# A change to a kernel

A Trainium2 kernel in Tile for eight cores. Each change is traced through the code before it is run; then its result is given, and at the end why.

## The inputs

From the reference program:

~~~python
D_MODEL = 1024
BATCH = 1
SEQ = 512
DEPTH = 1
HEAD_DIM = 64
RWKV_WIDTH = D_MODEL // 2
MOBA_WIDTH = D_MODEL - RWKV_WIDTH
RWKV_HEADS = RWKV_WIDTH // HEAD_DIM
MOBA_HEADS = MOBA_WIDTH // HEAD_DIM
DECAY_RANK = 32
AAA_RANK = 32
GATE_RANK = 96
GN_EPS = 64e-5
L2_EPS = 1e-12
MOBA_BLOCK = 256
MOBA_TOPK = 3
Q_CHUNK = 128
N_GROUPS = 4
EXPERTS_PER_GROUP = 8
D_EXPERT = 256
EXPERT_TOPK = 2
LN_EPS = 1e-5
DEEPNORM_ALPHA = float((2 * DEPTH) ** 0.25)
DEEPNORM_BETA = float((8 * DEPTH) ** -0.25)
NEG_INF = -1e30
RWKV_SPLITS = (RWKV_WIDTH, RWKV_WIDTH, RWKV_WIDTH, DECAY_RANK, AAA_RANK, GATE_RANK)
MOBA_SPLITS = (MOBA_WIDTH, MOBA_WIDTH, MOBA_WIDTH)
RWKV_COLS = sum(RWKV_SPLITS)
IN_COLS = RWKV_COLS + sum(MOBA_SPLITS)
kernel_name = "rwkv7_moba_hier_moe_deepnorm"
_drawn_inputs = setup_float32
def setup_float32(seed: int = 0) -> dict:
    key = jax.random.key(0)
    ks = jax.random.split(key, 32)
    f32 = jnp.float32
    D = D_MODEL
    nrm = lambda k, shape, s: jax.random.normal(k, shape, f32) * s
    return {
        "x": nrm(ks[0], (BATCH, SEQ, D), 1.0),
        "w_in": nrm(ks[1], (D, IN_COLS), D ** -0.5),
        "mu_shift": jax.random.uniform(ks[2], (RWKV_COLS,), f32),
        "w0": nrm(ks[3], (RWKV_WIDTH,), 0.5),
        "w_lora_up": nrm(ks[4], (DECAY_RANK, RWKV_WIDTH), 0.1 * DECAY_RANK ** -0.5),
        "a0": nrm(ks[5], (RWKV_WIDTH,), 0.1),
        "a_lora_up": nrm(ks[6], (AAA_RANK, RWKV_WIDTH), 0.1 * AAA_RANK ** -0.5),
        "g_lora_up": nrm(ks[7], (GATE_RANK, RWKV_WIDTH), GATE_RANK ** -0.5),
        "k_k": 0.85 + nrm(ks[8], (RWKV_WIDTH,), 0.05),
        "k_a": 1.0 + nrm(ks[9], (RWKV_WIDTH,), 0.05),
        "r_k": nrm(ks[10], (RWKV_HEADS, HEAD_DIM), 0.1),
        "gn_w": 1.0 + nrm(ks[11], (RWKV_WIDTH,), 0.01),
        "gn_b": nrm(ks[12], (RWKV_WIDTH,), 0.01),
        "w_out": nrm(ks[13], (D, D), DEEPNORM_BETA * D ** -0.5),
        "ln1_g": 1.0 + nrm(ks[14], (D,), 0.01),
        "ln1_b": nrm(ks[15], (D,), 0.01),
        "w_group": nrm(ks[16], (D, N_GROUPS), D ** -0.5),
        "b_group": nrm(ks[17], (N_GROUPS,), 0.01),
        "w_expert": nrm(ks[18], (D, N_GROUPS * EXPERTS_PER_GROUP), D ** -0.5),
        "b_expert": nrm(ks[19], (N_GROUPS * EXPERTS_PER_GROUP,), 0.01),
        "w1_exp": nrm(ks[20], (N_GROUPS, EXPERTS_PER_GROUP, D, D_EXPERT), D ** -0.5),
        "w3_exp": nrm(ks[21], (N_GROUPS, EXPERTS_PER_GROUP, D, D_EXPERT), D ** -0.5),
        "w2_exp": nrm(ks[22], (N_GROUPS, EXPERTS_PER_GROUP, D_EXPERT, D), DEEPNORM_BETA * D_EXPERT ** -0.5),
        "ln2_g": 1.0 + nrm(ks[23], (D,), 0.01),
        "ln2_b": nrm(ks[24], (D,), 0.01),
    }
def setup_float32(seed=0):
    import zlib
    import numpy as np
    out = dict(_drawn_inputs(seed))
    spreads = {}
    factors = {'w_lora_up': 8.0,
     'a0': 3.434,
     'a_lora_up': 4.569,
     'k_k': 8.0,
     'k_a': 3.345,
     'gn_w': 8.0,
     'gn_b': 8.0,
     'ln1_g': 3.723,
     'ln1_b': 3.895,
     'b_group': 8.0,
     'b_expert': 6.824,
     'ln2_g': 5.815,
     'ln2_b': 5.697}
    for name, (base, spread) in spreads.items():
        noise = np.random.default_rng([zlib.crc32(name.encode()), seed]).standard_normal(out[name].shape)
        drawn = base * np.exp(spread * noise) if base else spread * noise
        out[name] = __import__('jax').numpy.asarray(drawn.astype(out[name].dtype))
    for name, factor in factors.items():
        out[name] = (out[name] * factor).astype(out[name].dtype)
    return out
def setup_inputs():
    return {k: jnp.asarray(v).astype(jnp.bfloat16) for k, v in setup_float32(0).items()}
~~~

## The kernel

This version passes the check below. Parts that the changes do not touch are left out, as marked.

~~~python
import contextlib
import math
import ml_dtypes
import numpy as np
import concourse.bass as bass
import concourse.tile as tile
from concourse import mybir
F32 = mybir.dt.float32
BF = mybir.dt.bfloat16
ACT = mybir.ActivationFunctionType
ALU = mybir.AluOpType
AX = mybir.AxisListType
GROUPS = [list(range(8))]
ALPHA = float(2 ** 0.25)
CDEC = 0.5 * math.exp(-0.5)
CAP = 64
def input_shard_spec():
    ax = ("core_a", "core_b", "hbm")
    return {
        "w0": (ax,), "a0": (ax,), "k_k": (ax,), "k_a": (ax,),
        "gn_w": (ax,), "gn_b": (ax,), "r_k": (ax, None),
        "w_lora_up": (None, ax), "a_lora_up": (None, ax), "g_lora_up": (None, ax),
        "w1_exp": (("core_a", "core_b"), "hbm", None, None),
        "w3_exp": (("core_a", "core_b"), "hbm", None, None),
        "w2_exp": (("core_a", "core_b"), "hbm", None, None),
    }
# ... lines 27 to 69 left out
    def pack(d, dt):
        off, arrs, o = {}, [], 0
        for k, v in d.items():
            v = np.asarray(v, np.float32)
            off[k] = (o, v.shape[1])
            o += v.shape[1]
            arrs.append(v)
        return np.concatenate(arrs, 1).astype(dt), off
# ... lines 78 to 81 left out
def kernel(tc: tile.TileContext, ins: dict, outs: list) -> None:
# ... lines 83 to 95 left out
    mm = nc.tensor.matmul
    V, S, G = nc.vector, nc.scalar, nc.gpsimd
    with tc.sbuf_pool(name="sp", bufs=1) as sp, contextlib.ExitStack() as es:
        ph1 = tc.sbuf_pool(name="sb1", bufs=1)
        sb = ph1.__enter__()
        pools = [tc.psum_pool(name="psa", bufs=3), tc.psum_pool(name="psb", bufs=2), tc.psum_pool(name="pse", bufs=2), tc.psum_pool(name="psc", bufs=1)]
        pa_, pb_, pe_, pc_ = [p.__enter__() for p in pools]
        def mkps(pool, nm):
            return lambda shape=(128, 512), dt=F32: pool.tile(list(shape), dt, name=nm, tag=nm)
        ps, psf, psq, pst = mkps(pa_, "ps"), mkps(pb_, "pf"), mkps(pe_, "pq"), mkps(pc_, "pt")
        pid = nc.sync.partition_id()
        XS = sb.tile([128, 4, 1024], BF, name="XS")
        IDB = sp.tile([128, 128], BF, name="IDB")
        CB = sp.tile([128, ba.shape[1]], BF, name="CB")
        IO = sp.tile([128, CAP * 16], BF, name="IO")
        CE = sp.tile([128, ea.shape[1]], F32, name="CE")
        CF = sp.tile([128, fa.shape[1]], F32, name="CF")
        W = sb.tile([128, 8, 544], BF, name="W")
# ... lines 114 to 120 left out
        PV = sb.tile([32, 128], BF, name="PV")
        J_WA, J_R, J_K, J_V, J_W0, J_A0, J_KK, J_KA, _ = range(9)
        V.memset(PV[:], 0.0)
        wu = sb.tile([128, 512], BF, name="wu")
        V.memset(wu[:], 0.0)
        wa = sb.tile([1, 8], F32, name="wa")
        V.memset(wa[:], 0.0)
        WLb = sb.tile([64, 64], BF, name="WLb")
        PV2 = sb.tile([32, 128], BF, name="PV2")
# ... lines 130 to 133 left out
        S.dma_start(out=PV[6:7, 0:64], in_=ins["k_k"][:].unsqueeze(0))
        S.dma_start(out=PV[7:8, 0:64], in_=ins["k_a"][:].unsqueeze(0))
        S.activation(wa[:], wa[:], ACT.Exp)
        S.dma_start(out=W[:, :, 0:64], in_=wv[:, :, 1536:1600])
        WL = sb.tile([128, 64], F32, name="WL")
        WG = sb.tile([96, 64], F32, name="WG")
        Ka = sb.tile([68, 512], BF, name="Ka")
        Qa = sb.tile([68, 512], BF, name="Qa")
        GNW = sb.tile([128, 64], F32, name="GNW")
        GNB = sb.tile([128, 64], F32, name="GNB")
        XO = sp.tile([128, 512], BF, name="XO")
        WO = sp.tile([128, 8, 1024], BF, name="WO")
        LNP = sp.tile([2, 4, 512], BF, name="LNP")
        WR = sp.tile([128, 8, 36], F32, name="WR")
        BR = sp.tile([1, 36], F32, name="BR")
        W1 = [sp.tile([128, 8, 256], BF, name=f"W1_{e}") for e in range(4)]
        W3 = [sp.tile([128, 8, 256], BF, name=f"W3_{e}") for e in range(4)]
        W2 = [sp.tile([128, 2, 1024], BF, name=f"W2_{e}") for e in range(4)]
        def small_loads():
            G.dma_start(out=PV[0:1, 0:64], in_=mu[1536:1600].unsqueeze(0))
            for r, nme in ((4, "w0"), (5, "a0")):
                G.dma_start(out=PV[r:r + 1, 0:64], in_=ins[nme][:].unsqueeze(0))
            G.dma_start(out=WLb[0:32, :], in_=ins["w_lora_up"][:, :])
            G.dma_start(out=WLb[32:64, :], in_=ins["a_lora_up"][:, :])
            G.dma_start(out=PV2[0:1, 0:64], in_=ins["r_k"][:, :])
            G.dma_start(out=PV2[1:2, 0:96], in_=mu[1600:1696].unsqueeze(0))
            G.dma_start(out=WG[:], in_=ins["g_lora_up"][:, :])
            G.dma_start(out=GNW[:], in_=ins["gn_w"][:].partition_broadcast(128))
            G.dma_start(out=GNB[:], in_=ins["gn_b"][:].partition_broadcast(128))
        def router_loads():
            G.dma_start(out=WR[:, :, 0:4], in_=ins["w_group"].rearrange("(k p) c -> p k c", p=128))
            G.dma_start(out=WR[:, :, 4:36], in_=ins["w_expert"].rearrange("(k p) c -> p k c", p=128))
            G.dma_start(out=BR[:, 0:4], in_=ins["b_group"][:].unsqueeze(0))
            G.dma_start(out=BR[:, 4:36], in_=ins["b_expert"][:].unsqueeze(0))
        nc.sync.dma_start(out=PV[1:4, 0:64], in_=mu[0:1536].rearrange("(a b) -> a b", a=3)[:, bass.ds(pid * 64, 64)])
        nc.sync.dma_start(out=W[:, :, 160:224], in_=wv[:, :, bass.ds(pid * 64 + 512, 64)])
# ... lines 170 to 190 left out
        def late_loads():
            for e in range(4):
                nc.sync.dma_start(out=W2[e][:], in_=ins["w2_exp"][0, e].rearrange("(k p) d -> p k d", p=128))
        halves = [slice(0, 64), slice(64, 128)]
        HP = [(i, a) for i in range(4) for a in range(2)]
        ENG = mybir.EngineType
        ms1 = tc.manual_schedule(engines={ENG.PE, ENG.Activation, ENG.DVE, ENG.Pool})
        ms1.__enter__()
        xT = sb.tile([128, 8, 576], BF, name="xT")
        DP = sb.tile([128, 4, 65], F32, name="DP")
        mh = sp.tile([128, 4], F32, name="mh")
        V.memset(xT[:, :, 0:1], 0.0)
        V.memset(DP[:, :, 0:1], 1.0)
        V.memset(mh[:], -0.5)
        pw = ps()
        for _ in range(9):
            mm(pw[:], wu[:, 0:128], wu[:], start=True, stop=True)
        small_loads()
        for i in range(4):
            tp = (ps if i < 3 else psq)((128, 8, 128), BF)
            for k in range(8):
                nc.tensor.transpose(tp[:, k, :], XS[:, i, k * 128:(k + 1) * 128], idb)
            V.tensor_copy(xT[:, 0:5, 1 + i * 128:129 + i * 128], tp[:, 0:5, :])
            S.copy(xT[:, 5:8, 1 + i * 128:129 + i * 128], tp[:, 5:8, :])
        def par_proj(c0):
            t = ps((128, 4, 65))
            for k in range(8):
                for a in range(2):
                    rhs = xT[:, k, a * 64:a * 64 + 512].rearrange("p (i c) -> p i c", c=128)[:, :, 0:65]
                    mm(t[a * 64:(a + 1) * 64, :, :], W[:, k, c0:c0 + 64], rhs, start=(k == 0), stop=(k == 7))
            return t
        def mix_a(p, j, name):
            t = sb.tile([128, 4, 64], F32, name=name)
            S.activation(t[:], p[:, :, 1:65], ACT.Identity, scale=col(OM, j))
            return t
        def mix_b(t, p, j):
            V.scalar_tensor_tensor(t[:], p[:, :, 0:64], col(PT, j), t[:], op0=ALU.mult, op1=ALU.add)
        col = lambda t, j, n=128: t[0:n, j:j + 1]
        PT = sb.tile([128, 32], F32, name="PT")
        OM = sb.tile([128, 32], F32, name="OM")
        PH = sb.tile([128, 32], F32, name="PH")
        OH = sb.tile([128, 32], F32, name="OH")
        V.tensor_copy(PV[0:8, 64:128], PV[0:8, 0:64])
        pt = psf((128, 32), BF)
        nc.tensor.transpose(pt[:], PV[:], idb[0:32, 0:32])
        V.tensor_copy(PT[:], pt[:])
        V.tensor_scalar(OM[:], PT[:], -1.0, 1.0, op0=ALU.mult, op1=ALU.add)
        V.tensor_scalar(PH[:], PT[:], 0.5, None, op0=ALU.mult)
        V.tensor_scalar(OH[:], PT[:], -0.5, 1.0, op0=ALU.mult, op1=ALU.add)
        for a in range(2):
            V.tensor_copy(WL[halves[a], :], WLb[:])
        pA = par_proj(0)
        pk = par_proj(160)
        LA = mix_a(pA, J_WA, "LA")
        mix_b(LA, pA, J_WA)
        LT = sb.tile([128, 4, 64], F32, name="LT")
# ... lines 247 to 249 left out
        mix_b(kx, pk, J_K)
        za = [psf((128, 4, 64)), psf((128, 4, 64))]
        for q in range(2):
            for a in range(2):
# ... lines 254 to 257 left out
        tz = sb.tile([128, 256], F32, name="tz")
        ta = sb.tile([128, 4, 64], F32, name="ta")
        S.activation(tz[:], za[0][:], ACT.Tanh, bias=col(PH, J_W0), scale=0.5)
        V.tensor_scalar(tz[:], tz[:], 1.0, None, op0=ALU.add)
        sq = sb.tile([128, 4, 64], F32, name="sq")
        S.activation(sq[:], kx[:], ACT.Square, scale=col(PT, J_KK))
        S.activation(ta[:], za[1][:], ACT.Tanh, bias=col(PH, J_A0), scale=0.5)
        Lc = sb.tile([128, 256], F32, name="Lc")
        V.tensor_tensor_scan(Lc[:], cb("rst"), tz[:], 0.0, op0=ALU.mult, op1=ALU.add)
        na = sb.tile([128, 4, 64], F32, name="na")
        kt = sb.tile([128, 4, 64], F32, name="kt")
        bb = sb.tile([128, 4, 64], F32, name="bb")
        KP = sb.tile([128, 4, 64], F32, name="KP")
        G.tensor_scalar(na[:], ta[:], -0.5, -0.5, op0=ALU.mult, op1=ALU.add)
        G.tensor_tensor(bb[:], kx[:], na[:], op=ALU.mult)
        G.tensor_scalar(kt[:], ta[:], col(PH, J_KA), col(OH, J_KA), op0=ALU.mult, op1=ALU.add)
        G.tensor_tensor(KP[:], kx[:], kt[:], op=ALU.mult)
        GD = sb.tile([96, 512], F32, name="GD")
        GA = sb.tile([128, 4, 64], F32, name="GA")
        GB = sb.tile([128, 4, 64], F32, name="GB")
        rk = sb.tile([128, 4, 64], F32, name="rk")
        bs = sb.tile([128, 4], F32, name="bs")
        PT2 = sb.tile([128, 2], F32, name="PT2")
        OM2 = sb.tile([128, 1], F32, name="OM2")
        Yh = sp.tile([128, 8, 2, 64], BF, name="Yh")
        Vm = sb.tile([128, 4, 64], BF, name="Vm")
        VV = sb.tile([128, 4, 64], F32, name="VV")
        t_ = {}
        def qk_mm(h):
            if h == 0:
                t_["c"] = psq()
            for k in (2 * h, 2 * h + 1):
                mm(t_["c"][:], W[:, k, 352:480], xT[:, k, 1:513], start=(k == 0), stop=(k == 7))
        def qk_ev():
            S.activation(Qa[0:64, :], t_["c"][0:64, :], ACT.Copy, scale=0.125)
            S.copy(Ka[0:64, :], t_["c"][64:128, :])
        def vm_mm(h):
            if h == 0:
                t_["vm"] = psq((128, 4, 64))
            for i in (h,):
                for k in range(8):
                    mm(t_["vm"][:, i, :], xT[:, k, 1 + i * 128:129 + i * 128], W[:, k, 480:544], start=(k == 0), stop=(k == 7))
        def vm_ev():
            S.copy(Vm[:], t_["vm"][:])
        def gd_mm(h):
            if h == 0:
                t_["gd"] = psq()
            for k in (2 * h, 2 * h + 1):
                mm(t_["gd"][0:96, :], W[:, k, 64:160], xT[:, k, 1:513], start=(k == 0), stop=(k == 7))
        def par2():
            V.tensor_copy(PV2[0:1, 64:128], PV2[0:1, 0:64])
            p = psf((128, 32), BF)
            nc.tensor.transpose(p[:], PV2[:], idb[0:32, 0:32])
            V.tensor_copy(PT2[:], p[:, 0:2])
            V.tensor_scalar(OM2[:], PT2[:, 1:2], -1.0, 1.0, op0=ALU.mult, op1=ALU.add)
        def gd_a():
            S.activation(GD[:], t_["gd"][0:96, :], ACT.Identity, scale=OM2[0:96, :])
        def gd_b():
            V.scalar_tensor_tensor(GD[:, 1:512], t_["gd"][0:96, 0:511], PT2[0:96, 1:2], GD[:, 1:512], op0=ALU.mult, op1=ALU.add)
        def gd_c():
            S.activation(GD[:], GD[:], ACT.Tanh, scale=0.5)
            G.tensor_scalar(GD[:], GD[:], 0.5, 0.5, op0=ALU.mult, op1=ALU.add)
        def score(i):
            n = (i + 1) * 128
            sc = t_["sc", i] = psq()
            mm(sc[:, 0:n], Qa[:, i * 128:(i + 1) * 128], Ka[:, 0:n], start=True, stop=False)
            mm(sc[:, i * 128:n], idb, cb("cm"), start=False, stop=True)
        def rmax(i):
            n = (i + 1) * 128
            mx = t_["mx", i] = sb.tile([128, 1], F32, name=f"mx{i}")
            V.reduce_max(mx[:], t_["sc", i][:, 0:n], axis=AX.X)
            V.tensor_scalar(mx[:], mx[:], -1.0, None, op0=ALU.mult)
        def expo(i):
            n = (i + 1) * 128
            Pp = t_["P", i] = sb.tile([128, 512], BF, name=f"Pp{i}")
            sm = t_["sm", i] = sb.tile([128, 1], F32, name=f"sm{i}")
            S.activation(Pp[:, 0:n], t_["sc", i][:, 0:n], ACT.Exp, bias=t_["mx", i][:], accum_out=sm[:])
        def rscale(i):
            n = (i + 1) * 128
            Pp, sm = t_["P", i], t_["sm", i]
            V.reciprocal(sm[:], sm[:])
            G.tensor_scalar(Pp[:, 0:n], Pp[:, 0:n], sm[:], 0.0, op0=ALU.mult, op1=ALU.add)
        def flip(i):
            tp = t_["tp", i] = psq((128, 4, 128), BF)
            for j in range(i + 1):
                nc.tensor.transpose(tp[:, j, :], t_["P", i][:, j * 128:(j + 1) * 128], idb)
        def pcopy(i):
            Pq = t_["Pq", i] = sb.tile([128, 4, 128], BF, name=f"Pq{i}")
            S.copy(Pq[:, 0:i + 1, :], t_["tp", i][:, 0:i + 1, :])
        def pv_mm(i):
            ty = t_["ty", i] = psq((128, 2, 64))
            for j in range(i + 1):
                mm(ty[64:128, :, :], Vm[:, j, :], t_["Pq", i][:, j, :], start=(j == 0), stop=(j == i))
        def put(i):
            ty = t_["ty", i]
            yo = sb.tile([128, 2, 64], F32, name=f"yo{i}")
            S.copy(yo[64:128], ty[64:128])
            G.tensor_copy(Yh[64:128, 2 * i:2 * i + 2, 0, :], yo[64:128])
            G.tensor_tensor(Yh[64:128, 2 * i:2 * i + 2, 1, :], yo[64:128], Yh[64:128, 2 * i:2 * i + 2, 0, :], op=ALU.subtract)
        def gate_pg():
            t_["g"] = psf((128, 4, 64))
            for i in range(4):
                mm(t_["g"][:, i, :], GD[:, i * 128:(i + 1) * 128], WG[:], start=True, stop=True)
        def gate_pb():
            t_["b"] = psf((128, 4))
            for i, a in HP:
                hs = halves[a]
                mm(t_["b"][hs, i:i + 1], rk[hs, i, :], PT2[hs, 0:1], start=True, stop=True)
        def gate_bs():
            S.copy(bs[:], t_["b"][:])
        def gate_ga():
            V.tensor_tensor(GA[:], t_["g"][:], GNW[:].unsqueeze(1).to_broadcast([128, 4, 64]), op=ALU.mult)
        def gate_gb():
            for i in range(4):
                S.activation(GB[:, i, :], VV[:, i, :], ACT.Copy, scale=bs[:, i:i + 1])
            G.tensor_tensor(GB[:], GB[:], GNB[:].unsqueeze(1).to_broadcast([128, 4, 64]), op=ALU.add)
        def gate_gc():
            V.tensor_tensor(GB[:], GB[:], t_["g"][:], op=ALU.mult)
        rr = mix_a(pr, J_R, "rr")
        n2 = ps((128, 4))
        for i, a in HP:
            hs = halves[a]
            mm(n2[hs, i:i + 1], sq[hs, i, :], ce("ones")[hs, 0:1], start=True, stop=True)
        qk_mm(0)
        qk_mm(1)
        DI = sb.tile([128, 4, 64], F32, name="DI")
        Lv = Lc[:].rearrange("p (i c) -> p i c", c=64)
        S.activation(DP[:, :, 1:65], Lv, ACT.Exp, scale=-CDEC)
        S.activation(DI[:], Lv, ACT.Exp, scale=CDEC)
        rn = sb.tile([128, 4], F32, name="rn")
        V.tensor_scalar(rn[:], n2[:], 1e-24, None, op0=ALU.max)
        V.reciprocal(rn[:], rn[:])
        dg = sb.tile([128, 4, 64], F32, name="dg")
        id24 = ce("id2").unsqueeze(1).to_broadcast([128, 4, 64])
        V.tensor_tensor(dg[:], id24, rn[:].unsqueeze(2).to_broadcast([128, 4, 64]), op=ALU.mult)
        nb = ps((128, 4, 64))
        for a in range(2):
            hs = halves[a]
            mm(nb[hs, :, :], ce("ones")[hs, :], dg[hs, :, :], start=True, stop=True)
        RA = sb.tile([128, 4, 2, 64], F32, name="RA")
        KB = sb.tile([128, 4, 2, 64], F32, name="KB")
        V.scalar_tensor_tensor(RA[:, :, 1, :], kx[:], col(PT, J_KK), DP[:, :, 0:64], op0=ALU.mult, op1=ALU.mult)
        V.scalar_tensor_tensor(bb[:], bb[:], col(PT, J_KK), DI[:], op0=ALU.mult, op1=ALU.mult)
        V.tensor_tensor(KB[:, :, 1, :], bb[:], nb[:], op=ALU.mult)
        qk_mm(2)
        vv = mix_a(pv, J_V, "vv")
        DS = sb.tile([128, 4], F32, name="DS")
        for a in range(2):
            S.copy(DS[halves[1 - a], :], DP[halves[a], :, 64])
        MLT = cb("mlt").unsqueeze(1).to_broadcast([128, 4, 64])
        MLE = cb("mle").unsqueeze(1).to_broadcast([128, 4, 64])
        mLb = cb("mL").unsqueeze(1).to_broadcast([128, 4, 64])
        pNt = ps((128, 4, 64))
        pN = ps((128, 4, 64))
        for i, a in HP:
            mm(pNt[halves[a], i, :], KB[halves[a], i, 1, :], RA[halves[a], i, 1, :], start=True, stop=True)
        for i, a in HP:
            mm(pN[halves[a], i, :], RA[halves[a], i, 1, :], KB[halves[a], i, 1, :], start=True, stop=True)
        mix_b(rr, pr, J_R)
        P = sb.tile([128, 4, 64], BF, name="P0")
        PTt = sb.tile([128, 4, 64], BF, name="PT0")
        NT = sb.tile([128, 4, 64], F32, name="NT")
        TB = sb.tile([128, 4, 64], BF, name="TB0")
        V.tensor_tensor(PTt[:], pNt[:], MLT, op=ALU.mult)
        V.tensor_tensor(P[:], pN[:], mLb, op=ALU.mult)
        V.tensor_tensor(NT[:], pNt[:], MLT, op=ALU.mult)
        G.tensor_tensor(TB[:], NT[:], id24, op=ALU.add)
        G.tensor_tensor(rk[:], rr[:], KP[:], op=ALU.mult)
        router_loads()
        qk_mm(3)
        qk_ev()
        V.tensor_tensor(KB[:, :, 0, :], KP[:], DI[:], op=ALU.mult)
        V.tensor_tensor(RA[:, :, 0, :], rr[:], DP[:, :, 1:65], op=ALU.mult)
        NA = sb.tile([128, 4, 64], F32, name="NA")
        MRB = sb.tile([128, 4, 64], F32, name="MRB")
        MRK = sb.tile([128, 4, 64], F32, name="MRK")
        KT = sb.tile([128, 4, 2, 64], F32, name="KT")
        RH = sb.tile([128, 4, 2, 64], F32, name="RH")
        st_ = {}
        def tr_v():
            st_["v"] = psf((128, 4, 64))
            for i, a in HP:
                mm(st_["v"][halves[a], i, :], vv[halves[a], i, :], ce("id2")[halves[a], :], start=True, stop=True)
        def tr_v2():
            S.copy(VV[:], st_["v"][:])
        def tr(src, j, dst, e):
            def f():
                st_[dst] = psf((128, 4, 64))
                for i, a in HP:
                    mm(st_[dst][halves[a], i, :], src[halves[a], i, j, :], ce("id2")[halves[a], :], start=True, stop=True)
            return f
        def mat(nm, kj, rj):
            def f():
                st_[nm] = psf((128, 4, 64))
                for i, a in HP:
                    mm(st_[nm][halves[a], i, :], KB[halves[a], i, kj, :], RA[halves[a], i, rj, :], start=True, stop=True)
            return f
        def zrhs():
            st_["z"] = psf((128, 4, 64))
            for i, a in HP:
                mm(st_["z"][halves[a], i, :], NA[halves[a], i, :], VV[halves[a], i, :], start=True, stop=True)
        def ev(fn):
            return fn
        pT = pst((128, 4, 64))
        def t_init():
            for a in range(2):
                hs = halves[a]
                mm(pT[hs, :, :], ce("id2")[hs, :], NT[hs, :, :], start=True, stop=False, skip_group_check=True)
                mm(pT[hs, :, :], IDB[hs, hs], IDB[hs, hs].unsqueeze(1).to_broadcast([64, 4, 64]), start=False, stop=False, skip_group_check=True)
        def powers(lv, P, PTt):
            p1t = ps((128, 4, 64)) if lv < 5 else None
            p1 = ps((128, 4, 64))
            if lv < 5:
                for i, a in HP:
                    mm(p1t[halves[a], i, :], P[halves[a], i, :], PTt[halves[a], i, :], start=True, stop=True)
            for i, a in HP:
                mm(p1[halves[a], i, :], PTt[halves[a], i, :], P[halves[a], i, :], start=True, stop=True)
            Pn = sb.tile([128, 4, 64], BF, name=f"P{lv}")
            PTn = sb.tile([128, 4, 64], BF, name=f"PT{lv}") if lv < 5 else None
            if lv < 5:
                V.tensor_copy(PTn[:], p1t[:])
            S.copy(Pn[:], p1[:])
            return Pn, PTn
        def grow(lv, Pl, TB):
            for i, a in HP:
                mm(pT[halves[a], i, :], Pl[halves[a], i, :], TB[halves[a], i, :], start=False, stop=(lv == 5), skip_group_check=True)
            if lv < 5:
                TBn = sb.tile([128, 4, 64], BF, name=f"TB{lv}")
                S.copy(TBn[:], pT[:])
                return TBn
        P1, PT1 = powers(1, P, PTt)
        t_init()
        mix_b(vv, pv, J_V)
        vm_mm(0)
        P2, PT2_ = powers(2, P1, PT1)
        TB = grow(1, P1, TB)
        vm_mm(1)
        mat("na", 0, 1)()
        P3, PT3 = powers(3, P2, PT2_)
        TB = grow(2, P2, TB)
        V.tensor_tensor(NA[:], st_["na"][:], MLT, op=ALU.mult)
        tr_v()
        tr_v2()
# ... lines 501 to 504 left out
        TB = grow(3, P3, TB)
        zrhs()
        tr(RA, 1, "k", 0)()
        S.copy(RH[:, :, 1, :], st_["z"][:])
        score(3)
        P5, _ = powers(5, P4, PT4)
        V.tensor_copy(RH[:, :, 0, :], st_["k"][:])
        TB = grow(4, P4, TB)
        tr(KB, 1, "kb", 0)()
        rmax(3)
        gd_mm(0)
        grow(5, P5, TB)
        expo(3)
        rscale(3)
        TT = sb.tile([128, 4, 64], F32, name="TT")
        S.copy(TT[:, 0:2], pT[:, 0:2])
        V.tensor_copy(TT[:, 2:4], pT[:, 2:4])
        V.tensor_copy(KT[:, :, 1, :], st_["kb"][:])
        tr(KB, 0, "kk", 0)()
        S.copy(KT[:, :, 0, :], st_["kk"][:])
        XX = sb.tile([128, 4, 2, 64], F32, name="XX")
        pxs = [ps((128, 2, 2, 64)), ps((128, 2, 2, 64))]
        for i, a in HP:
            mm(pxs[i // 2][halves[a], i % 2, :, :], TT[halves[a], i, :], RH[halves[a], i, :, :], start=True, stop=True)
        S.copy(XX[:, 0:2], pxs[0][:])
        V.tensor_copy(XX[:, 2:4], pxs[1][:])
        par2()
        gd_mm(1)
        mat("rb", 1, 0)()
        GT = sb.tile([128, 4, 64], F32, name="GT")
        QT = sb.tile([128, 4, 64], F32, name="QT")
        HH = sb.tile([128, 4, 64], F32, name="HH")
        for b in range(2):
            ph_ = ps((128, 2, 64))
            pg = ps((128, 2, 64))
            for j in range(2):
                i = 2 * b + j
                for a in range(2):
                    mm(pg[halves[a], j, :], XX[halves[a], i, 0, :], KT[halves[a], i, 1, :], start=True, stop=True)
            for j in range(2):
                i = 2 * b + j
                for a in range(2):
                    hs, ho = halves[a], halves[1 - a]
                    mm(ph_[ho, j, :], KT[hs, i, 0, :], VV[hs, i, :], start=True, stop=False)
                    mm(ph_[ho, j, :], KT[hs, i, 1, :], XX[hs, i, 1, :], start=False, stop=True)
            bl = slice(2 * b, 2 * b + 2)
            if b == 1:
                gd_mm(2)
            V.tensor_tensor(GT[:, bl], pg[:], id24[:, bl], op=ALU.add)
            V.tensor_tensor(HH[:, bl], ph_[:], DS[:, bl].unsqueeze(2).to_broadcast([128, 2, 64]), op=ALU.mult)
        Ss = [None, HH[halves[1], 0, :]] + [None] * 6
        def step(c):
            i, a = c // 2, c % 2
            hs, ho = halves[a], halves[1 - a]
            nx = sb.tile([128, 64], F32, name=f"S{c + 1}")
            pc = ps((128, 64))
            mm(pc[ho, :], GT[hs, i, :], Ss[c], start=True, stop=True)
            V.scalar_tensor_tensor(nx[ho, :], pc[ho, :], DS[ho, i:i + 1], HH[ho, i, :], op0=ALU.mult, op1=ALU.add)
            Ss[c + 1] = nx[ho, :]
        py = pst((128, 4, 64))
        def py_b(i):
            for a in range(2):
                hs = halves[a]
                c = 2 * i + a
                mm(py[hs, i, :], MRK[hs, i, :], VV[hs, i, :], start=True, stop=False)
                mm(py[hs, i, :], MRB[hs, i, :], XX[hs, i, 1, :], start=False, stop=(c == 0))
                if c > 0:
                    mm(py[hs, i, :], QT[hs, i, :], Ss[c], start=False, stop=True)
        mvs, rss, ycs, tys = {}, {}, {}, {}
        def gn_a(i):
            st = sb.tile([128, 6], F32, name=f"st{i}")
            mv = mvs[i] = sb.tile([128, 2], F32, name=f"mv{i}")
            rs = rss[i] = sb.tile([128, 1], F32, name=f"rs{i}")
            yc = ycs[i] = sb.tile([128, 64], F32, name=f"yc{i}")
            V.bn_stats(st[:], py[:, i, :])
            V.bn_aggr(mv[:], st[:])
            V.tensor_scalar(rs[:], mv[:, 1:2], 64e-5, None, op0=ALU.add)
            G.tensor_tensor(rs[:], rs[:], mh[:, 0:1], op=ALU.pow)
            V.scalar_tensor_tensor(yc[:], py[:, i, :], mv[:, 0:1], GA[:, i, :], op0=ALU.subtract, op1=ALU.mult)
        def gn_b(i):
            V.scalar_tensor_tensor(ycs[i][:], ycs[i][:], rss[i][:], GB[:, i, :], op0=ALU.mult, op1=ALU.add)
            ty = tys[i] = ps((64, 2, 64))
            nc.tensor.transpose(ty[:].rearrange("p a c -> p (a c)"), ycs[i][:], ce("id"))
        def gn_c(i):
            S.copy(Yh[0:64, 2 * i:2 * i + 2, 0, :], tys[i][:])
            V.tensor_tensor(Yh[0:64, 2 * i:2 * i + 2, 1, :], tys[i][:], Yh[0:64, 2 * i:2 * i + 2, 0, :], op=ALU.subtract)
        step(1)
        V.tensor_tensor(MRB[:], st_["rb"][:], MLE, op=ALU.mult)
        gd_mm(3)
        gd_a()
        step(2)
        gd_b()
        gd_c()
        mat("rk", 0, 0)()
        step(3)
        score(2)
        V.tensor_tensor(MRK[:], st_["rk"][:], MLE, op=ALU.mult)
        rmax(2)
        expo(2)
        rscale(2)
        pq = psf((128, 4, 64))
        for i, a in HP:
            mm(pq[halves[a], i, :], XX[halves[a], i, 0, :], MRB[halves[a], i, :], start=True, stop=True)
        step(4)
        V.tensor_tensor(QT[:], pq[:], RA[:, :, 0, :], op=ALU.add)
        flip(3)
        pcopy(3)
        step(5)
        gate_pb()
        gate_bs()
        gate_gb()
        score(1)
        rmax(1)
        expo(1)
        rscale(1)
        pv_mm(3)
        step(6)
        gate_pg()
        gate_ga()
        flip(2)
        put(3)
        pcopy(2)
        gate_gc()
        score(0)
        py_b(0)
        gn_a(0)
        rmax(0)
        expo(0)
        py_b(1)
        gn_a(1)
        pv_mm(2)
        rscale(0)
        flip(1)
        pcopy(1)
        put(2)
        py_b(2)
        gn_a(2)
        gn_b(0)
        gn_c(0)
        flip(0)
        pcopy(0)
        pv_mm(1)
        py_b(3)
        gn_a(3)
        gn_b(1)
        put(1)
        gn_c(1)
        pv_mm(0)
        gn_b(2)
        put(0)
        gn_c(2)
        gn_b(3)
        gn_c(3)
        ms1.__exit__(None, None, None)
        for p in reversed(pools):
            p.__exit__(None, None, None)
        ph1.__exit__(None, None, None)
        ps = mkps(es.enter_context(tc.psum_pool(name="psd", bufs=8, reuse_waits="tile")), "pd")
        late_loads()
        sb = es.enter_context(tc.sbuf_pool(name="sb2", bufs=1, reuse_waits="tile"))
        Yr = sp.tile([128, 8, 2, 64], BF, name="Yr")
        Yhf = Yh[:].rearrange("p s b c -> p s (b c)")
        Yrf = Yr[:].rearrange("p s b c -> p s (b c)")
        with tc.collective(replica_groups=GROUPS, shared_outs=[Yrf], sems=1) as cc:
# ... lines 669 to 672 left out
        for j in range(4):
            pl = ps()
            mm(pl[:], cb("s1" if j < 2 else "s2")[0:2, :], LNP[:, j, :], start=True, stop=True)
            t = sb.tile([128, 512], F32, name=f"ln{j}")
            S.copy(t[:], pl[:])
            lnt.append(t)
        po = ps()
        for r in range(8):
            for b in range(2):
# ... lines 682 to 684 left out
        def ln_stats(src, jm, nm):
            st = sb.tile([128, 6], F32, name=nm + "st")
            mv = sb.tile([128, 2], F32, name=nm + "mv")
            m2 = sb.tile([128, 1], F32, name=nm + "m2")
            V.bn_stats(st[:], src)
            V.bn_aggr(mv[:], st[:])
            V.scalar_tensor_tensor(mv[:, 1:2], mv[:, 0:1], mv[:, 0:1], mv[:, 1:2], op0=ALU.mult, op1=ALU.add)
            pj = ps()
            mm(pj[:, 0:2], jm, mv[:], start=True, stop=True)
            ms = sb.tile([128, 2], F32, name=nm + "ms")
            V.tensor_copy(ms[:], pj[:, 0:2])
            V.tensor_tensor(m2[:], ms[:, 0:1], ms[:, 0:1], op=ALU.mult)
            V.scalar_tensor_tensor(m2[:], ms[:, 1:2], 1e-5, m2[:], op0=ALU.add, op1=ALU.subtract)
            G.tensor_tensor(m2[:], m2[:], mh[:, 0:1], op=ALU.pow)
            return ms, m2
        h0 = sb.tile([128, 512], F32, name="h0")
        V.scalar_tensor_tensor(h0[:], XO[:], ALPHA, po[:], op0=ALU.mult, op1=ALU.add)
        ms, rstd = ln_stats(h0[:], cf("j1"), "l1")
        V.tensor_scalar(h0[:], h0[:], ms[:, 0:1], rstd[:], op0=ALU.subtract, op1=ALU.mult)
        V.tensor_tensor(h0[:], h0[:], lnt[0][:], op=ALU.mult)
        hb = sb.tile([128, 512], BF, name="hb")
        hf = sb.tile([128, 512], F32, name="hf")
        V.tensor_tensor(hb[:], h0[:], lnt[1][:], op=ALU.add)
        V.tensor_tensor(hf[:], h0[:], lnt[1][:], op=ALU.add)
        HG = sb.tile([128, 8, 512], BF, name="HG")
        with tc.collective(replica_groups=GROUPS, shared_outs=[HG[:]], sems=1) as cc:
# ... lines 711 to 713 left out
        hT = sb.tile([128, 4, 2, 64], F32, name="hT")
        pt_ = ps((128, 4, 2, 64))
        for q in range(4):
            nc.tensor.transpose(pt_[:, q, :, :].rearrange("p a c -> p (a c)"), hf[:, q * 128:(q + 1) * 128], ce("id"))
        V.tensor_copy(hT[:], pt_[:])
        plg = ps()
        mm(plg[0:64, 0:36], ce("ones")[0:1, :], BR[:], start=True, stop=False)
        for q in range(4):
            for h in range(2):
                mm(plg[0:64, 0:36], hT[:, q, h, :], WR[:, h * 4 + q, :], start=False, stop=(q == 3 and h == 1))
        lg = sb.tile([64, 36], F32, name="lg")
        V.tensor_copy(lg[:], plg[0:64, 0:36])
        t8 = lambda nme, n=1: sb.tile([64, n], F32, name=nme)
        gm, gs, oh, ge = t8("gm"), t8("gs"), t8("oh", 4), t8("ge", 4)
        V.reduce_max(gm[:], lg[:, 0:4], axis=AX.X)
        V.tensor_scalar(oh[:], lg[:, 0:4], gm[:], 1e30, op0=ALU.is_equal, op1=ALU.mult)
        V.tensor_scalar(oh[:], oh[:], -1e30, None, op0=ALU.add)
        eg = t8("eg", 32)
        V.tensor_tensor(eg[:].rearrange("p (g e) -> p g e", g=4), lg[:, 4:36].rearrange("p (g e) -> p g e", g=4),
                        oh[:].unsqueeze(2).to_broadcast([64, 4, 8]), op=ALU.add)
        m8 = t8("m8", 8)
        V.max(m8[:], eg[:])
        G.tensor_scalar(gm[:], gm[:], -1.0, 0.0, op0=ALU.mult, op1=ALU.add)
        S.activation(ge[:], lg[:, 0:4], ACT.Exp, bias=gm[:], accum_out=gs[:])
        nm1 = t8("nm1")
# ... lines 739 to 741 left out
        S.activation(ex[:], eg[:], ACT.Exp, bias=nm1[:])
        V.scalar_tensor_tensor(gs[:], e2[:], 1.0, gs[:], op0=ALU.add, op1=ALU.mult)
        V.reciprocal(gs[:], gs[:])
        V.tensor_scalar(eg[:], eg[:], m8[:, 1:2], gs[:], op0=ALU.is_ge, op1=ALU.mult)
        gt = t8("gt", 32)
        V.tensor_tensor(gt[:], ex[:], eg[:], op=ALU.mult)
        GR = sb.tile([128, 4, 4], F32, name="GR")
# ... lines 749 to 753 left out
        mk = sb.tile([128, 16], BF, name="mk")
        GRf = GR[:].rearrange("p i e -> p (i e)")
        V.tensor_scalar(mk[:], GRf, 0.0, None, op0=ALU.is_gt)
        pps = ps()
        mm(pps[:, 0:16], cb("su"), mk[:], start=True, stop=False)
        for i in range(3):
            rhs = mk[:, i * 4:i * 4 + 4].unsqueeze(1).to_broadcast([128, 3 - i, 4])
            mm(pps[:, (i + 1) * 4:16].rearrange("p (i e) -> p i e", e=4), cb("on"), rhs, start=False, stop=(i == 2))
        tp1 = sb.tile([128, 16], BF, name="tp1")
        V.scalar_tensor_tensor(tp1[:], pps[:, 0:16], 1.0, mk[:], op0=ALU.add, op1=ALU.mult)
        Gh = sb.tile([128, 16], BF, name="Gh")
        V.tensor_scalar(Gh[:], GRf, 0.5, None, op0=ALU.mult)
        SE = sb.tile([128, CAP, 16], BF, name="SE")
        SG = sb.tile([128, CAP, 16], BF, name="SG")
        iov = IO[:].rearrange("p (s m) -> p s m", m=16)
        V.tensor_tensor(SE[:], iov, tp1[:].unsqueeze(1).to_broadcast([128, CAP, 16]), op=ALU.is_equal)
        V.tensor_tensor(SG[:], SE[:], Gh[:].unsqueeze(1).to_broadcast([128, CAP, 16]), op=ALU.mult)
        XG = sb.tile([128, 8, 4, 64], BF, name="XG")
        for h in range(2):
            for dp in range(2):
                pgx = ps((128, 2, 4, 64))
                for dd in range(2):
                    dsl = slice((dp * 2 + dd) * 128, (dp * 2 + dd + 1) * 128)
# ... lines 777 to 780 left out
                V.tensor_copy(XG[:, k0, :, :], pgx[:, 0, :, :])
                S.copy(XG[:, k0 + 1, :, :], pgx[:, 1, :, :])
        SGT = sb.tile([128, 2, 4, 128], BF, name="SGT")
        psg = ps((128, 2, 4, 128), BF)
        for u in range(2):
            for i in range(4):
# ... lines 787 to 789 left out
        HD = sb.tile([128, 4, 2, 64], BF, name="HD")
        YG = sb.tile([128, 2, 1024], BF, name="YG")
        for u in range(2):
            p1 = ps((128, 2, 2, 64))
            p3 = ps((128, 2, 2, 64))
            for (pt1, Wx) in ((p1, W1), (p3, W3)):
                for e2_ in range(2):
# ... lines 797 to 800 left out
            th = sb.tile([128, 2, 2, 64], F32, name=f"th{u}")
            S.activation(th[:], p1[:], ACT.Tanh, scale=0.5)
            V.scalar_tensor_tensor(th[:], th[:], 1.0, p1[:], op0=ALU.add, op1=ALU.mult)
            V.tensor_tensor(HD[:, u * 2:u * 2 + 2, :, :], th[:], p3[:], op=ALU.mult)
# ... lines 805 to 815 left out
        PO = sb.tile([128, 4, 1024], BF, name="PO")
# ... lines 817 to 825 left out
        PR = sb.tile([128, 4096], BF, name="PR")
# ... lines 827 to 839 left out
        o1 = sb.tile([128, 512], F32, name="o1")
        V.tensor_scalar(o1[:], pf[:], ms[:, 0:1], rstd[:], op0=ALU.subtract, op1=ALU.mult)
        V.tensor_tensor(o1[:], o1[:], lnt[2][:], op=ALU.mult)
        ob = sb.tile([128, 512], BF, name="ob")
        V.tensor_tensor(ob[:], o1[:], lnt[3][:], op=ALU.add)
        OG = sb.tile([128, 8, 512], BF, name="OG")
# ... lines 846 to 855 left out
~~~

## The check

Each version is built for the chip and then run in the instruction-level simulator with its race detector on. The run must end, and the outputs must be finite and agree with the reference within bounds. A version can fail by a data race, a semaphore race, a deadlock, NaN or inf, wrong values, a read of memory that it has not written, or a refusal by the build. The simulator fills memory that was never written with NaN and refuses most reads of bytes that still belong to an earlier tile. Tile gives a tile its slot at its first write; tiles of one tag take their slots in the order in which the code first writes them, while other ready work may be reordered; a deadlock over slots is found when the kernel is built. The race detector takes semaphore waits and drains, with what follows from them, as order. Queue order serves between TensorE's matmuls and transposes, except in the row-tile case below; on another engine it does not order a compute instruction's write after an earlier compute instruction's read, whatever the distance. It also counts as data races, when nothing orders them, two engines on one PSUM bank and 32-partition quadrant, reads included; two matmuls from different row tiles of one tiling mode into one bank and quadrant; and two Pool instructions in which different Q7 cores both read or both write the same 16 partitions, the cores being counted from each operand's start partition. A wait on an engine's compute instruction covers its earlier compute instructions. Most reads of SBUF or PSUM bytes last written under another tensor's name are refused, padding included.

## Change 1, to the kernel above

~~~diff
--- before.py
+++ after.py
@@ -301,7 +301,7 @@
             S.copy(Vm[:], t_["vm"][:])
         def gd_mm(h):
             if h == 0:
-                t_["gd"] = psq()
+                t_["gd"] = pst()
             for k in (2 * h, 2 * h + 1):
                 mm(t_["gd"][0:96, :], W[:, k, 64:160], xT[:, k, 1:513], start=(k == 0), stop=(k == 7))
         def par2():
@@ -350,10 +350,8 @@
                 mm(ty[64:128, :, :], Vm[:, j, :], t_["Pq", i][:, j, :], start=(j == 0), stop=(j == i))
         def put(i):
             ty = t_["ty", i]
-            yo = sb.tile([128, 2, 64], F32, name=f"yo{i}")
-            S.copy(yo[64:128], ty[64:128])
-            G.tensor_copy(Yh[64:128, 2 * i:2 * i + 2, 0, :], yo[64:128])
-            G.tensor_tensor(Yh[64:128, 2 * i:2 * i + 2, 1, :], yo[64:128], Yh[64:128, 2 * i:2 * i + 2, 0, :], op=ALU.subtract)
+            S.copy(Yh[64:128, 2 * i:2 * i + 2, 0, :], ty[64:128])
+            V.tensor_tensor(Yh[64:128, 2 * i:2 * i + 2, 1, :], ty[64:128], Yh[64:128, 2 * i:2 * i + 2, 0, :], op=ALU.subtract)
         def gate_pg():
             t_["g"] = psf((128, 4, 64))
             for i in range(4):
@@ -368,8 +366,7 @@
         def gate_ga():
             V.tensor_tensor(GA[:], t_["g"][:], GNW[:].unsqueeze(1).to_broadcast([128, 4, 64]), op=ALU.mult)
         def gate_gb():
-            for i in range(4):
-                S.activation(GB[:, i, :], VV[:, i, :], ACT.Copy, scale=bs[:, i:i + 1])
+            G.tensor_tensor(GB[:], VV[:], bs[:].unsqueeze(2).to_broadcast([128, 4, 64]), op=ALU.mult)
             G.tensor_tensor(GB[:], GB[:], GNB[:].unsqueeze(1).to_broadcast([128, 4, 64]), op=ALU.add)
         def gate_gc():
             V.tensor_tensor(GB[:], GB[:], t_["g"][:], op=ALU.mult)
@@ -473,7 +470,7 @@
             for i, a in HP:
                 mm(p1[halves[a], i, :], PTt[halves[a], i, :], P[halves[a], i, :], start=True, stop=True)
             Pn = sb.tile([128, 4, 64], BF, name=f"P{lv}")
-            PTn = sb.tile([128, 4, 64], BF, name=f"PT{lv}") if lv < 5 else None
+            PTn = sb.tile([128, 4, 64], BF, name=f"PX{lv}") if lv < 5 else None
             if lv < 5:
                 V.tensor_copy(PTn[:], p1t[:])
             S.copy(Pn[:], p1[:])
@@ -487,6 +484,7 @@
                 return TBn
         P1, PT1 = powers(1, P, PTt)
         t_init()
+        par2()
         mix_b(vv, pv, J_V)
         vm_mm(0)
         P2, PT2_ = powers(2, P1, PT1)
@@ -512,7 +510,6 @@
         TB = grow(4, P4, TB)
         tr(KB, 1, "kb", 0)()
         rmax(3)
-        gd_mm(0)
         grow(5, P5, TB)
         expo(3)
         rscale(3)
@@ -521,6 +518,7 @@
         V.tensor_copy(TT[:, 2:4], pT[:, 2:4])
         V.tensor_copy(KT[:, :, 1, :], st_["kb"][:])
         tr(KB, 0, "kk", 0)()
+        score(2)
         S.copy(KT[:, :, 0, :], st_["kk"][:])
         XX = sb.tile([128, 4, 2, 64], F32, name="XX")
         pxs = [ps((128, 2, 2, 64)), ps((128, 2, 2, 64))]
@@ -528,9 +526,14 @@
             mm(pxs[i // 2][halves[a], i % 2, :, :], TT[halves[a], i, :], RH[halves[a], i, :, :], start=True, stop=True)
         S.copy(XX[:, 0:2], pxs[0][:])
         V.tensor_copy(XX[:, 2:4], pxs[1][:])
-        par2()
+        gd_mm(0)
         gd_mm(1)
         mat("rb", 1, 0)()
+        flip(3)
+        rmax(2)
+        expo(2)
+        rscale(2)
+        pcopy(3)
         GT = sb.tile([128, 4, 64], F32, name="GT")
         QT = sb.tile([128, 4, 64], F32, name="QT")
         HH = sb.tile([128, 4, 64], F32, name="HH")
@@ -561,29 +564,31 @@
             mm(pc[ho, :], GT[hs, i, :], Ss[c], start=True, stop=True)
             V.scalar_tensor_tensor(nx[ho, :], pc[ho, :], DS[ho, i:i + 1], HH[ho, i, :], op0=ALU.mult, op1=ALU.add)
             Ss[c + 1] = nx[ho, :]
-        py = pst((128, 4, 64))
+        pys = {}
         def py_b(i):
+            py = pys[i] = ps((128, 64))
             for a in range(2):
                 hs = halves[a]
                 c = 2 * i + a
-                mm(py[hs, i, :], MRK[hs, i, :], VV[hs, i, :], start=True, stop=False)
-                mm(py[hs, i, :], MRB[hs, i, :], XX[hs, i, 1, :], start=False, stop=(c == 0))
+                mm(py[hs, :], MRK[hs, i, :], VV[hs, i, :], start=True, stop=False)
+                mm(py[hs, :], MRB[hs, i, :], XX[hs, i, 1, :], start=False, stop=(c == 0))
                 if c > 0:
-                    mm(py[hs, i, :], QT[hs, i, :], Ss[c], start=False, stop=True)
+                    mm(py[hs, :], QT[hs, i, :], Ss[c], start=False, stop=True)
         mvs, rss, ycs, tys = {}, {}, {}, {}
         def gn_a(i):
             st = sb.tile([128, 6], F32, name=f"st{i}")
             mv = mvs[i] = sb.tile([128, 2], F32, name=f"mv{i}")
             rs = rss[i] = sb.tile([128, 1], F32, name=f"rs{i}")
             yc = ycs[i] = sb.tile([128, 64], F32, name=f"yc{i}")
-            V.bn_stats(st[:], py[:, i, :])
+            V.bn_stats(st[:], pys[i][:])
             V.bn_aggr(mv[:], st[:])
             V.tensor_scalar(rs[:], mv[:, 1:2], 64e-5, None, op0=ALU.add)
             G.tensor_tensor(rs[:], rs[:], mh[:, 0:1], op=ALU.pow)
-            V.scalar_tensor_tensor(yc[:], py[:, i, :], mv[:, 0:1], GA[:, i, :], op0=ALU.subtract, op1=ALU.mult)
+            V.scalar_tensor_tensor(yc[:], pys[i][:], mv[:, 0:1], GA[:, i, :], op0=ALU.subtract, op1=ALU.mult)
         def gn_b(i):
             V.scalar_tensor_tensor(ycs[i][:], ycs[i][:], rss[i][:], GB[:, i, :], op0=ALU.mult, op1=ALU.add)
-            ty = tys[i] = ps((64, 2, 64))
+        def gn_t(i):
+            ty = tys[i] = psf((64, 2, 64))
             nc.tensor.transpose(ty[:].rearrange("p a c -> p (a c)"), ycs[i][:], ce("id"))
         def gn_c(i):
             S.copy(Yh[0:64, 2 * i:2 * i + 2, 0, :], tys[i][:])
@@ -592,68 +597,66 @@
         V.tensor_tensor(MRB[:], st_["rb"][:], MLE, op=ALU.mult)
         gd_mm(3)
         gd_a()
+        mat("rk", 0, 0)()
         step(2)
         gd_b()
         gd_c()
-        mat("rk", 0, 0)()
-        step(3)
-        score(2)
-        V.tensor_tensor(MRK[:], st_["rk"][:], MLE, op=ALU.mult)
-        rmax(2)
-        expo(2)
-        rscale(2)
+        score(1)
         pq = psf((128, 4, 64))
         for i, a in HP:
             mm(pq[halves[a], i, :], XX[halves[a], i, 0, :], MRB[halves[a], i, :], start=True, stop=True)
-        step(4)
-        V.tensor_tensor(QT[:], pq[:], RA[:, :, 0, :], op=ALU.add)
-        flip(3)
-        pcopy(3)
-        step(5)
-        gate_pb()
-        gate_bs()
-        gate_gb()
-        score(1)
+        step(3)
+        V.tensor_tensor(MRK[:], st_["rk"][:], MLE, op=ALU.mult)
+        flip(2)
         rmax(1)
         expo(1)
         rscale(1)
         pv_mm(3)
-        step(6)
+        pcopy(2)
+        step(4)
+        V.tensor_tensor(QT[:], pq[:], RA[:, :, 0, :], op=ALU.add)
+        gate_pb()
+        score(0)
+        gate_bs()
+        put(3)
+        gate_gb()
+        step(5)
         gate_pg()
-        gate_ga()
-        flip(2)
-        put(3)
-        pcopy(2)
-        gate_gc()
-        score(0)
-        py_b(0)
-        gn_a(0)
         rmax(0)
         expo(0)
+        rscale(0)
+        py_b(0)
+        pv_mm(2)
+        gate_ga()
+        flip(1)
+        step(6)
+        pcopy(1)
         py_b(1)
+        gate_gc()
+        gn_a(0)
+        put(2)
         gn_a(1)
-        pv_mm(2)
-        rscale(0)
-        flip(1)
-        pcopy(1)
-        put(2)
+        pv_mm(1)
         py_b(2)
+        flip(0)
+        gn_b(0)
+        pcopy(0)
+        put(1)
+        gn_t(0)
         gn_a(2)
-        gn_b(0)
+        gn_b(1)
+        py_b(3)
+        gn_t(1)
+        pv_mm(0)
         gn_c(0)
-        flip(0)
-        pcopy(0)
-        pv_mm(1)
-        py_b(3)
         gn_a(3)
-        gn_b(1)
-        put(1)
         gn_c(1)
-        pv_mm(0)
         gn_b(2)
+        gn_t(2)
         put(0)
+        gn_b(3)
+        gn_t(3)
         gn_c(2)
-        gn_b(3)
         gn_c(3)
         ms1.__exit__(None, None, None)
         for p in reversed(pools):
~~~

### Trace

1. Hunks in order.
 - `gd_mm` takes its bank from `pst()` (tag pt, 1 slot) instead of `psq()` (tag pq, 2 slots).
 - `put` drops `yo{i}` and both Pool instructions; ScalarE writes `Yh[64:128,...,0,:]` and VectorE writes the residue from PSUM.
 - `gate_gb` replaces four ScalarE copies with one Pool multiply by a broadcast `bs`.
 - `powers` renames `PT{lv}` to `PX{lv}`.
 - `par2()` moves up behind `t_init()`. `gd_mm(0)` moves below the `XX` copies. `score(2)`, `flip(3)`, `rmax/expo/rscale(2)` and `pcopy(3)` move up.
 - `py` becomes four `ps((128, 64))` tiles. `gn_b` is split into `gn_b` and `gn_t`, and `ty` moves to `psf`.
 - The tail is reordered.

2. Tag pt: does `gd` meet a live tile? The writers are `pT` (`t_init`, `grow(1..5)`), then `gd`. The last readers of `pT` are `S.copy(TT[:, 0:2], ...)` and `V.tensor_copy(TT[:, 2:4], ...)`, both coded ahead of `gd_mm(0)` and dependent on `grow(5)`. Py no longer uses the tag. Calls 0, 1, 2 (inside b==1) and 3 cover k = 0..7, start at k=0 and stop at k=7, with `gd_a` after them. The shape is 512 fp32, one bank. One slot is enough.

3. Tag pq, two slots, order of first writes: ..., c, vm, sc3, sc2, tp3, sc1, tp2, ty3, sc0, ty2, tp1, ty1, tp0, ty0. Is some release coded behind the write that needs it, with a circular dependency?
 - sc2: sc3 was released by `expo(3)`.
 - tp3: sc3's bank or vm's. `vm_ev` lies in the omitted part; sc3 is gone, and with sc2 still held, vm must be gone too.
 - sc1: `expo(2)` and `pcopy(3)` are both earlier.
 - tp2: the other bank is free.
 - ty3: sc1 and tp2 are held; `rmax(1)`, `expo(1)` come before `pv_mm(3)` and need only score(1).
 - sc0: `pcopy(2)` is earlier.
 - ty2: `expo(0)` and `put(3)` are earlier.
 - tp1: the sc0 bank.
 - ty1: `put(2)`, `pcopy(1)` are earlier.
 - tp0: one of the same pair.
 - ty0: `put(1)`, `pcopy(0)` are earlier.
 Every release precedes its taker in code, so no cycle forms here.

4. Tag pf, two slots: za0, za1, p (par2), na, v, z, k, kb, kk, rb, rk, pq, b, g, ty0..ty3. At `par2`, could `pv` hold a slot, since `mix_b(vv, pv, J_V)` now follows? `par_proj` allocates with `ps(...)`; the line producing `pv` is left out, but the printed projection helper uses tag ps. p needs za0 or za1, which were read by the `tz`/`ta` activations. Later:
 - pq is first written with rk still unread, and rb's reader, `MRB`, is earlier.
 - b needs MRK or QT done; both are.
 - g: `gate_bs` is earlier.
 - ty0: b's slot.
 - ty1: g's slot, and `gate_gc` is earlier.
 - ty2: `gn_c(0)` is earlier.
 - ty3: `gn_c(1)` is earlier.
 Also free of a cycle.

5. Tag ps, three slots. Each `step` uses one bank, released by its `scalar_tensor_tensor`. Py0 is written before step(6), so py0, pc6 and py1 can be live together: exactly three, with pc5 already read. py2 comes after `gn_a(0)` and `gn_a(1)`; py3 comes after `gn_a(2)`. At `powers(2)`, `mix_b(vv, pv)` still precedes it in code, and VectorE reaches it after `par2`, whose transpose sits on TensorE before `powers(2)`. TensorE order is powers(1), t_init, the PV2 transpose, vm_mm(0), powers(2), so VectorE's wait on the transpose is met before TensorE needs the `pv` bank.

6. The name clash: `PT2` is both par2's [128,2] F32 tile and, formerly, the level-2 power tile. With bufs=1 and equal tags they share a slot. After moving `par2` ahead of `powers(2)`, the old name would have had `PT2` live until `gate_pb` while `powers(2)` wanted the slot. Is it still so? `name=f"PX{lv}"` separates them. PX1 to PX4 are written by `V.tensor_copy(PTn[:], p1t[:])` and read via returned handles. `PT0` keeps its own name. Space: one 512-byte slot more, four `yo` tiles of 512 bytes less.

7. Par2's operands: `PV2` is filled by `small_loads` (r_k row, mu row), issued much earlier; a memset, if any, is in the omitted lines, and the set of bytes read has not changed. `PT2` and `OM2` are written before `gd_a`, `gd_b` and `gate_pb`. Holds.

8. `put`: in0 is PSUM, in1 is SBUF at partition 64, and the output is SBUF bf16. One PSUM tensor input agrees with the PSUM page of the Trainium skill. ScalarE and VectorE both read ty's bank; do they overlap? VectorE's in1 is the `Yh[...,0,:]` that ScalarE writes, a true dependency, so it waits. `gn_c` writes partitions 0 to 63 and `put` 64 to 127, disjoint. The hi/lo arithmetic is unchanged: hi = bf16(ty), lo = ty minus hi.

9. `gate_gb`: `VV`, `bs` and `GB` are SBUF F32, so Pool touches no PSUM. `bs[:].unsqueeze(2)` gives [128,4,64] matching `VV`, the same per-column scale as before. All operands start at partition 0, so core k keeps its own 16 partitions across both Pool instructions. The second reads GB elements the first wrote, a tracked dependency. Then `gate_gc` on VectorE waits for Pool. `bs` is written by `gate_bs`, earlier.

10. py matmuls: half a contracts partitions of half a into output half a, so row tiles never share a quadrant. For i=0: a=0 has c=0, stop on the second matmul; a=1 has c=1 and `Ss[1] = HH[64:128,0,:]`, operand partitions equal. i=1 needs Ss[2], Ss[3], long done. i=3 needs Ss[6] and Ss[7]; step(6) sets Ss[7] before `py_b(3)`. A start in one half clears bits only on its two quadrants. QT, MRK and MRB all precede `py_b(0)`.

11. Tail data order. `gn_a(0)` needs GA: `gate_ga` is earlier. `gn_b(0)` needs GB after `gate_gc`: earlier. Each `gn_t(i)` follows `gn_b(i)`, each `gn_c(i)` follows `gn_t(i)`. `flip(i)` follows `rscale(i)` for 3, 2, 1, 0. `pv_mm(i)` follows `pcopy(i)` for all four, and `put(i)` follows `pv_mm(i)`. `mat("rk")` precedes MRK. `gd_c` precedes `gate_pg`.

12. Score(2) is raised to between `kk` and its copy: Qa and Ka are complete since `qk_ev`. VectorE then waits in `rscale(2)` for `expo(2)`; ScalarE has only the `XX` copy before it, whose matmuls precede on TensorE. No loop.

13. Weighing: no fault was found. The riskiest access is the early `PT2` write beside the power tiles, closed by `name=f"PX{lv}"`; next the one-slot `gd`, closed by the two `TT` copies ahead of `gd_mm(0)`. What remains open is the left-out allocation of `pv` and `vm_ev`. The forecast is that the check is passed.

Verdict before the run: it passes the check (chance of passing: 88 in 100).

### Result

The version passed the check.

## Why change 1 passed

A near version deadlocked:

~~~text
concourse.bass_interp.DeadlockException: Deadlock detected!
Tile PT2_527 (needed by I-528, InstTensorCopy from kernel.py::475) is waiting for a slot of tag 'PT2' (without tag= or offset=, a tile's tag is its name) of pool 'sb1' (bufs=1); all of that tag's slots are held by PT2_379.
If the tiles on a line above must be live at the same time, raise bufs= for their tag or give some of them another tag.
Core 0, ins I-559, InstMatmult from kernel.py::469 deadlocked waiting for instruction I-528, InstTensorCopy from kernel.py::475 to complete in instruction I-559
[cut]
~~~

From that version to this one:

~~~diff
--- before.py
+++ after.py
@@ -471,5 +471,5 @@
                 mm(p1[halves[a], i, :], PTt[halves[a], i, :], P[halves[a], i, :], start=True, stop=True)
             Pn = sb.tile([128, 4, 64], BF, name=f"P{lv}")
-            PTn = sb.tile([128, 4, 64], BF, name=f"PT{lv}") if lv < 5 else None
+            PTn = sb.tile([128, 4, 64], BF, name=f"PX{lv}") if lv < 5 else None
             if lv < 5:
                 V.tensor_copy(PTn[:], p1t[:])
~~~

The change moves `par2()` from behind the `XX` copies to just after `t_init()`. That made tag `PT2` the likeliest place to break. `par2` writes `PT2 = sb.tile([128, 2], F32, name="PT2")`, and `gd_b` and `gate_pb` read it much later. Pool `sb1` has `bufs=1`, and a tile without a tag takes its name as tag. With `name=f"PT{lv}"`, `powers(2)` would ask for that same slot.

The near version does exactly this. The message says tile `PT2_527`, needed by `I-528` (an InstTensorCopy, here `V.tensor_copy(PTn[:], p1t[:])`), waits for tag `PT2`, held by `PT2_379`. `PT2_379` is then the [128, 2] tile that `par2` writes, the only other tile of that name in the printed code. `I-559`, a matmul in `powers`, waits for `I-528`. The holder's readers stand later in the in-order VectorE and TensorE queues, so the slot never comes free.

The only differing line, `name=f"PX{lv}"`, gives the power tile its own tag. In the kernel before the change, the shared name was harmless: the level-2 tile was written and then read by `powers(3)` before `par2()` first wrote the other tile.

The rule is that equal tags share `bufs` slots in order of first write. It comes from the message and the stated check. The build finds this deadlock, so no program would reach a chip.

The trace in hindsight. Step 6 decided it: the clash and the line that separates the names.

Step 6 also says "one 512-byte slot more". One more tag does exist, but `PX1` to `PX4` replace four 512-byte tiles, and `PT2` now holds only [128, 2] F32, 8 bytes before padding.

Step 12 says "ScalarE has only the `XX` copy before it". Between `score(2)` and `expo(2)` stands also `S.copy(KT[:, :, 0, :], st_["kk"][:])`; its matmuls come before `score(2)`, so the conclusion stands.

Step 4's list of tag pf leaves out the first tile, `pt = psf((128, 32), BF)`, without effect.

Steps 3, 4 and 7 rested partly on left-out lines (`vm_ev`, the allocation of `pv`, any memset of `PV2`). The pass settles these for the simulator.

To carry over. When a block that writes a named tile is moved ahead in a pool with `bufs=1`, expand every formatted tile name in the loops it now precedes and check that none equals a name still live.
